# A change to a kernel

A Trainium2 kernel in raw Bass. Each change is traced through the code before it is run; then its result is given, and at the end why.

## The inputs

From the reference program:

~~~python
D_MODEL = 1024
BATCH = 1
SEQ = 512
DEPTH = 2
CHUNK = 64
N_MIXERS = 2
RWKV_HEAD = 64
RWKV_HEADS = D_MODEL // RWKV_HEAD
DECAY_LORA = 64
AAA_LORA = 64
MV_LORA = 32
GATE_LORA = 160
GN_EPS = 64e-5
CONV_WIDTH = 31
FFN_CONV_WIDTH = 3
D_FF = 2816
MEM_TOKENS = 256
XATTN_HEADS = 4
XATTN_HEAD_DIM = D_MODEL // XATTN_HEADS
NORM_EPS = 1e-6
LN_EPS = 1e-5
DEPTH_2 = 1
Q_BLOCK = 128
GLA_HEADS = 4
GLA_DK = 64
GLA_DV = 128
GLA_LOWRANK = 16
GLA_TAU = 16.0
FOX_HEADS = 8
FOX_HD = 64
CONV_W = 3
EPS = 1e-6
GLA_WIDTH = GLA_HEADS * GLA_DV
FOX_WIDTH = FOX_HEADS * FOX_HD
IN_SPLITS = (GLA_HEADS * GLA_DK, GLA_HEADS * GLA_DK, GLA_WIDTH, GLA_WIDTH, GLA_LOWRANK,
             FOX_WIDTH, FOX_WIDTH, FOX_WIDTH, FOX_HEADS, D_MODEL, D_MODEL)
IN_COLS = sum(IN_SPLITS)
IN_OFFSETS = tuple(int(v) for v in np.cumsum(IN_SPLITS)[:-1])
_drawn_inputs = setup_inputs
def setup_inputs(seed=0):
    out = dict(first_inputs(seed))
    for name, value in second_inputs(seed + 1).items():
        if name != "x":
            out[name + "_2"] = value
    return out
def setup_inputs(seed=0):
    import zlib
    import numpy as np
    out = dict(_drawn_inputs(seed))
    spreads = {}
    factors = {'mem_norm_g': 4.211,
     'norm_xattn_g': 6.365,
     'rwkv_w1': 2.908,
     'rwkv_w2': 2.832,
     'rwkv_ln_b': 3.326,
     'conv_b_in': 4.234,
     'conv_ln_b': 4.352,
     'conv_b_out': 2.736,
     'norm_mix_g_2': 3.566,
     'gla_alpha_b_2': 3.462,
     'gla_out_norm_g_2': 8.0,
     'fox_q_norm_g_2': 8.0,
     'fox_k_norm_g_2': 8.0,
     'gate_b_2': 3.801,
     'norm_ffn_g_2': 12.033,
     'conv_b_2': 16.646,
     'norm_final_g_2': 7.821}
    for name, (base, spread) in spreads.items():
        noise = np.random.default_rng([zlib.crc32(name.encode()), seed]).standard_normal(out[name].shape)
        drawn = base * np.exp(spread * noise) if base else spread * noise
        out[name] = __import__('jax').numpy.asarray(drawn.astype(out[name].dtype))
    for name, factor in factors.items():
        out[name] = (out[name] * factor).astype(out[name].dtype)
    return out
~~~

## The kernel

This version passes the check below. Parts that the changes do not touch are left out, as marked.

~~~python
from contextlib import ExitStack
import numpy as np
import concourse.bass as bass
from concourse import mybir
F32 = mybir.dt.float32
F32R = mybir.dt.float32r
ALU = mybir.AluOpType
ACT = mybir.ActivationFunctionType
AX = mybir.AxisListType
P = 128
D = 1024
KT = D // P
T = 512
MEM = 256
FF = 2816
FT = FF // P
# ... lines 17 to 20 left out
CONVW = 31
PETAPS = 7
# ... lines 23 to 35 left out
UNIT0 = {}
_u = 0
for _name, _n in STREAM:
    UNIT0[_name] = _u
# ... lines 40 to 92 left out
class Chain:
    def __init__(self, eng, sem):
        self.eng, self.sem, self.base, self.n, self.at = eng, sem, 0, 0, None
    def step(self, ins):
        ins.then_inc(self.sem, 1)
        self.n += 1
    def wait(self, back=0):
        v = self.base + self.n - back
        self.eng.wait_ge(self.sem, v if self.at is None else self.at + v)
    def enter(self, i, stride):
        self.base, self.n, self.at = self.base + self.n, 0, i * stride
    def leave(self, rounds, stride):
        assert self.n == stride, (self.n, stride)
        self.base, self.n, self.at = self.base + stride * rounds, 0, None
class Plan:
    def __init__(self):
        self.total, self.first = {}, {}
    def take(self, stage, **counts):
        for what, n in counts.items():
            self.first[stage, what] = self.total.get(what, 0)
            self.total[what] = self.first[stage, what] + n
    def norm(self, stage, split=True):
        n = KT if split else 0
        self.take(stage, sq=KT, rstd=1, split=n, val=n)
    def __call__(self, stage, what):
        return self.first[stage, what]
def build_program(nc, dram):
    plan = Plan()
    plan.norm("norm0", split=False)
    plan.take("norm0", total=1)
    for m in "wag":
        plan.take("mix" + m, split=KT, val=KT)
    plan.take("mid", split=1)
    plan.take("mixk", split=KT, val=KT)
    plan.take("gmid", split=2)
    for m in "rv":
        plan.take("mix" + m, split=KT, val=KT)
    plan.take("knorm", sq=KT)
    for stage, n in (("lora_in", 2), ("gate_in", 2), ("w2", 8), ("a2", 8), ("k", 8), ("r", 8), ("v", 8),
                     ("g2", 8), ("o", 8)):
        plan.take(stage, tile=n)
# ... lines 134 to 140 stand in the diff
            plan.norm("norm_conv")
            plan.take("norm_conv", total=1)
            plan.take("cin", tile=16)
            plan.norm("norm_mem1")
            plan.take("kv1", tile=12)
            plan.take("ln", sq=KT, rstd=1, split=KT)
            plan.take("cout", tile=8, x=KT)
# ... lines 148 to 155 stand in the diff
        plan.norm(f"norm_ffn{l}")
        plan.take(f"norm_ffn{l}", total=1)
        plan.take(f"up{l}", tile=2 * FT, split=FT, val=FT, conv=2 * FT)
        plan.take(f"down{l}", tile=8, x=KT)
    plan.take("norm_h", sq=2 * KT, rstd=1, split=KT, val=KT, total=1)
    plan.take("final", x=KT)
    plan.take("in2", tile=41)
    plan.take("fox_norm", sq=8)
    plan.take("gla", sq=4, split=4)
    plan.take("fox", split=4)
    plan.take("branch", tile=16, full=8, split=KT, val=KT)
    plan.take("out2", tile=8, x=KT)
    plan.norm("norm_ffn2")
    plan.take("norm_ffn2", total=1)
# ... lines 170 to 173 left out
    with ctx:
# ... lines 175 to 177 left out
        def at(name, shape, dtype, offset):
            assert offset + size(shape) <= nc.sbuf_usable_end, (name, offset)
            return nc.alloc_sbuf_tensor_at(name, shape, dtype, offset=offset)
# ... lines 181 to 202 left out
        sq = place("sq", [P, 2, T])
        rstd_at = cursor[0]
        rstd = place("rstd", [P, T])
        zone = cursor[0]
        ident, ones, blk64 = (common[:, j * P:(j + 1) * P] for j in range(3))
        b_eps, b_ln, b_gn, b_rn, b_q, b_eps2 = (eps[:, j:j + 1] for j in range(6))
        MU = {"r": 0, "w": 1, "k": 2, "v": 3, "a": 4, "g": 5}
        def x(k):
            return xt[:, k, 1:T + 1]
        def pc(name, k=0):
            c = k + PCOL[name]
            return par[:, c:c + 1] if isinstance(c, int) else par[:, bass.ds(c, 1)]
# ... lines 215 to 218 left out
        yx_at = cursor[0]
# ... lines 220 to 249 left out
        CC = both("c", [P, 4, CH])
        m_ac = c_core[:, 0:192]
        m_n16, m_a16, m_a32, m_a64 = (c_core[:, 192 + j * P:192 + (j + 1) * P] for j in range(4))
# ... lines 253 to 258 stand in the diff
        vals = place("vals", [P, KT, MEM])
        vtok = place("vtok", [P, 2, D])
        delta1 = place("delta1", [P, 2, T])
# ... lines 262 to 268 left out
        assert cursor[0] == yx_at
        cursor[0] = yx_at + 2048
# ... lines 271 to 285 left out
        gp = place("gp", [P, KT, T + CONVW - 1])
        diag = [place("diag1", [P, PETAPS, P])]
# ... lines 288 to 320 left out
        bank = [psum[:, i, :] for i in range(8)]
# ... lines 322 to 328 left out
        units_used = sem("units_used")
# ... lines 330 to 332 left out
        sq_ready, sq_used = sem("sq_ready"), sem("sq_used")
# ... lines 334 to 336 left out
        sum_mm, acc_ready = sem("sum_mm"), sem("acc_ready")
# ... lines 338 to 355 left out
        diag_ready, tap_mm, tap_ready = sem("diag_ready"), sem("tap_mm"), sem("tap_ready")
        pad_ready, glu_ready, u_ready, mean_mm, uc_ready = (
# ... lines 358 to 368 left out
        UC = SLOTS
        SC = 2
# ... lines 371 to 378 left out
        def count(r, per, n):
# ... lines 380 to 398 left out
        def _(pool):
# ... lines 400 to 402 left out
            with pool.Fori(0, UNITS // SLOTS) as i:
                for s in range(SLOTS):
                    pool.wait_ge(units_used, i * SLOTS + s + 1)
# ... lines 406 to 412 left out
        def _(pe):
            pe.sem_inc(units_used, UC)
            pe.sem_inc(sq_used, SC)
            pe.sem_inc(core_pe, NCPE)
            pe.sem_inc(bonus_mm, SC)
# ... lines 418 to 426 left out
            def part(stage, k):
                pe.wait_ge(lo_ready, plan(stage, "split") + k + 1 + SC)
            def dense(stage, source, hi, lo, n=T, units=None, skip=0, also=None):
                u0, t0 = UNIT0[stage] + skip, plan(stage, "tile") + skip
                with pe.Fori(0, (units or dict(STREAM)[stage]) // SLOTS) as i:
                    for s in range(SLOTS):
# ... lines 433 to 439 left out
                        mm.then_inc(units_used, 1)
                        if also:
                            also(i, s)
            def tile(stage, j, source, hi, lo):
                u, t = UNIT0[stage] + j, plan(stage, "tile") + j
                split_unit(u)
                free_bank(t)
                for k in range(KT):
# ... lines 448 to 456 stand in the diff
                    for s in range(4):
                        free_bank(i * 4 + (t0 + s))
                        for k in range(FT):
# ... lines 460 to 466 left out
                            if k % BLOCKS == BLOCKS - 1 or k == FT - 1:
                                mm.then_inc(units_used, 1)
            def norm_sum(stage, n=T):
                for k in range(KT):
                    pe.wait_ge(sq_ready, plan(stage, "sq") + k + 1)
                    pe.matmul(bank[4][:, 0:n], ones, sq[:, k % 2, 0:n], start=(k == 0),
                              stop=(k == KT - 1)).then_inc(sq_used, 1)
# ... lines 474 to 476 left out
            for j, m in enumerate("wa"):
# ... lines 478 to 481 left out
                mm.then_inc(units_used if j else tile_full, 1)
            for j in range(2):
# ... lines 484 to 489 left out
                mm.then_inc(units_used, 1)
            part("mid", 0)
            for stage in ("w2", "a2"):
                u, t0 = UNIT0[stage], plan(stage, "tile")
                split_unit(u)
                for j in range(KT):
                    free_bank(t0 + j)
                    product(bank[(t0 + j) % 4][:, :], u % SLOTS, j, midh[:, :], midl[:, :], True, True)\
                        .then_inc(units_used if j == KT - 1 else tile_full, 1)
# ... lines 499 to 628 left out
            def prepare(r, ahead, what, groups=(0, 1)):
                c = (parity(r) + ahead) % 2
                def ready(sem_, per, n):
# ... lines 632 to 664 left out
            for j in range(KT):
# ... lines 666 to 673 left out
                mm_.then_inc(units_used if j % 4 == 3 else tile_full, 1)
# ... lines 675 to 692 left out
            norm_sum("norm_mem0", MEM)
            dense("o", "post", acth, actl, units=4, skip=4)
            def values_by_token(l):
                for mt in range(2):
                    for c in range(2):
                        for j in range(4):
                            ins = pe.transpose(bank[4 + 2 * mt + c][:, j * P:(j + 1) * P],
                                               vals[:, 4 * c + j, mt * P:(mt + 1) * P], ident)
# ... lines 701 to 707 stand in the diff
                values_by_token(0)
            def attention(l):
                def scores(h):
                    for tt in range(4):
# ... lines 712 to 716 left out
                dense(f"q{l}", f"norm_x{l}", acth, actl, units=4)
# ... lines 718 to 720 left out
                dense(f"q{l}", f"norm_x{l}", acth, actl, units=4, skip=4)
# ... lines 722 to 748 left out
            def ffn(l):
                up, norm = f"up{l}", f"norm_ffn{l}"
                tile(up, 0, norm, acth, actl)
                norm_total(norm)
                dense(up, norm, acth, actl, units=2 * FT - 4, skip=1)
                for j in range(2 * FT - 3, 2 * FT):
                    tile(up, j, norm, acth, actl)
# ... lines 756 to 772 stand in the diff
                taps(2)
# ... lines 774 to 780 stand in the diff
                    pe.wait_ge(u_ready, k + 1)
                    ins = pe.matmul(bank[5][:, :], ones, ub[:, k, :], start=(k == 0), stop=(k == KT - 1))
                ins.then_inc(mean_mm, 1)
                norm_sum("ln")
                dense("cout", "ln", acth, actl)
                dense("kv1b", "norm_mem1", memh, meml, n=MEM)
                norm_total("norm_x1")
                pe.wait_ge(rstd_ready, plan("norm_x1", "rstd") + 1)
                pe.wait_ge(evacuated, plan("kv1b", "tile") + 4 + UC)
                values_by_token(1)
            def hybrid():
# ... lines 792 to 795 left out
                pe.matmul(bank[5][:, :], ones, acc_y[:, :], start=True, stop=True).then_inc(sum_mm, 1)
# ... lines 797 to 800 left out
                pe.wait_ge(rstd_ready, plan("norm_h", "rstd") + 1)
# ... lines 802 to 957 left out
        def _(act):
# ... lines 959 to 962 left out
            def square(stage, source, n=T, ready=None):
                with act.Fori(0, KT // 2) as i:
                    for s in range(2):
                        if ready:
                            ready(i * 2 + s)
                        act.wait_ge(sq_used, i * 2 + (plan(stage, "sq") + s + 1))
                        hold()
                        act.activation(sq[:, s, 0:n], source(i * 2 + s), ACT.Square).then_inc(sq_ready, 1)
            def rsqrt(stage, bias, n=T):
                act.wait_ge(sq_used, plan(stage, "sq") + KT + SC)
                chain.step(act.activation(rstd[:, 0:n], bank[4][:, 0:n], ACT.Ln, bias=bias, scale=1.0 / D))
                chain.wait()
                act.activation(rstd[:, 0:n], rstd[:, 0:n], ACT.Exp, scale=-0.5).then_inc(rstd_ready, 1)
            def x_is_ready(stage):
                return lambda k: act.wait_ge(x_ready, k + (plan(stage, "x") + 1 + SC))
            def mix_part(k, name):
                act.activation(parts[:, k, :], x(k), ACT.Identity,
                               scale=omu[:, bass.ds(k + MU[name] * KT, 1)]).then_inc(part_ready, 1)
# ... lines 981 to 994 left out
            def tile_seq(name, rounds=2):
                u0, t0 = UNIT0[name], plan(name, "tile")
                with act.Fori(0, rounds) as i:
                    for s in range(4):
                        act.wait_ge(units_used, i * 4 + (u0 + s + 1 + UC))
# ... lines 1000 to 1003 left out
            def deltas(stage, buf, per, bias=None, skip=0, count=8):
                t0, x0 = plan(stage, "tile"), plan(stage, "x") + skip
                with act.Fori(0, count // 4) as i:
                    for s in range(4):
                        act.wait_ge(units_used, i * (4 * per) + (UNIT0[stage] + (skip + s + 1) * per + UC))
                        act.wait_ge(x_ready, i * 4 + (x0 + s + 1))
# ... lines 1010 to 1022 stand in the diff
                                       bias=bias(i * 4 + s) if bias else 0.0).then_inc(evacuated, 1)
                        act.wait_ge(x_ready, i * 4 + (x0 + s + 1 + SC))
# ... lines 1025 to 1031 stand in the diff
                        act.wait_ge(val_ready, i * 4 + (v0 + s + 1))
                        hold()
                        act.activation(acth[:, i * 4 + s, :], tmp[:, (g0 + s) % 2, :], ACT.Identity).then_inc(hi_ready, 1)
            def total_rms(norm):
                act.wait_ge(sum_mm, plan(norm, "total") + 1)
                chain.step(act.activation(rstd[:, :], bank[4], ACT.Ln, bias=b_eps, scale=1.0 / D))
                chain.wait()
                act.activation(rstd[:, :], rstd[:, :], ACT.Exp, scale=-0.5).then_inc(rstd_ready, 1)
            for k in range(KT):
                act.wait_ge(x_in[k // 2], 16)
                act.wait_ge(sq_used, plan("norm0", "sq") + k + 1)
                act.activation(sq[:, k % 2, :], x(k), ACT.Square).then_inc(sq_ready, 1)
# ... lines 1044 to 1052 left out
            def reuse(stage):
                return lambda: act.wait_ge(units_used, UNIT0[stage] + dict(STREAM)[stage] + UC)
# ... lines 1055 to 1059 left out
            act.wait_ge(units_used, 1 + UC)
# ... lines 1061 to 1063 left out
            for j in range(2):
                act.wait_ge(units_used, 2 + j + UC)
                act.activation(gbuf[:, j, :], bank[2 + j][:, :], ACT.Sigmoid).then_inc(evacuated, 1)
            act.wait_ge(units_used, UNIT0["lora_in"] + 1 + UC)
            g0, v0 = plan("mixk", "split"), plan("mixk", "val")
            for n in range(4):
# ... lines 1070 to 1072 left out
                stage, bias, to, full = (("w2", "w0", "w", 2), ("a2", "a0", "a", 9))[n // 2]
# ... lines 1074 to 1090 left out
            for s in range(4):
                for j in (2 * s, 2 * s + 1):
                    act.wait_ge(sq_used, plan("knorm", "sq") + j + 1)
                    act.activation(sq[:, j % 2, :].rearrange("p (c t) -> p c t", t=CH),
                                   seq["k"][:, 8 * (j // 4):8 * (j // 4) + 8, j % 4, :], ACT.Square,
                                   scale=pc("k_k", j)).then_inc(sq_ready, 1)
# ... lines 1097 to 1199 left out
            for j in range(KT):
                if j % 4 == 3:
                    act.wait_ge(units_used, UNIT0["g2"] + j // 4 + 1 + UC)
# ... lines 1203 to 1207 left out
            def post_ln_(k):
                act.wait_ge(var_pe, k + 1)
                act.activation(grs[:, k, :], bank[2 + k % 4][:, :], ACT.Ln, bias=b_gn, scale=1.0 / CH).then_inc(post_ln, 1)
            for k in range(KT):
# ... lines 1212 to 1215 left out
                act.activation(sq[:, k % 2, :].rearrange("p (c t) -> p c t", t=CH),
                               seq["r"][:, 8 * half:8 * half + 8, q, :], ACT.Square).then_inc(post_sq, 1)
# ... lines 1218 to 1221 left out
            for k in range(KT):
                act.wait_ge(post_ln, k + 1)
                act.activation(grs[:, k, :], grs[:, k, :], ACT.Exp, scale=-0.5).then_inc(post_a, 1)
            for k in range(KT):
                act.wait_ge(val_ready, v0 + k + 1)
                act.activation(acth[:, k, :], tmp[:, (g0 + k) % 2, :], ACT.Identity).then_inc(hi_ready, 1)
            def memory_norm(l):
                stage = f"norm_mem{l}"
# ... lines 1230 to 1239 stand in the diff
                    for s in range(4):
                        act.wait_ge(units_used, i * 4 + (u0 + s + 1 + UC))
                        hold()
# ... lines 1243 to 1253 stand in the diff
                    act.wait_ge(vt_mm, 4 * l + j + 1)
                    act.activation(vtok[:, j // 2, (j % 2) * T:(j % 2 + 1) * T], bank[4 + j],
                                   ACT.Identity).then_inc(vt_ready, 1)
            def memory_side():
                evac("kv0", lambda k: keys[:, k, :], n=MEM, count=4)
                stream_norm(0)
                evac("kv0", lambda k: keys[:, k, :], n=MEM, count=4, skip=4)
                evac("kv0", lambda k: vals[:, k - 8, :], n=MEM, count=8, skip=8)
                values_by_token(0)
            def attention(l):
                def exps(h):
                    act.wait_ge(smax_ready, 4 * l + h + 1)
                    for tt in range(4):
                        ins = act.activation(prob[:, h % 2, tt, :],
                                             bank[4 + tt // 2][:, (tt % 2) * MEM:(tt % 2 + 1) * MEM], ACT.Exp,
                                             bias=snegm[:, h, tt:tt + 1], scale=1.0 / 16,
# ... lines 1270 to 1289 left out
            def ffn(l):
# ... lines 1291 to 1293 left out
                per = 2 if l < 2 else 1
                with act.Fori(0, FT // 2) as i:
                    for s in range(2):
                        act.wait_ge(conv_ready, i * (2 * per) + (c0 + per * s + 1 + UC))
# ... lines 1298 to 1308 left out
            def convolution():
                act.wait_ge(x_ready, plan("down0", "x") + KT + SC)
# ... lines 1311 to 1313 left out
                def gated(first, rounds):
                    u0, t0 = UNIT0["cin"] + 4 * first, plan("cin", "tile")
                    with act.Fori(0, rounds) as i:
                        for s in range(4):
                            k = i * 2 + (2 * first + s // 2)
                            act.wait_ge(units_used, i * 4 + (u0 + s + 1 + UC))
                            hold()
                            if s % 2:
                                ins = act.activation(glu[:, k, :], bank_of(t0 + s), ACT.Sigmoid,
                                                     bias=pc("conv_b_in", k + KT))
                            else:
                                ins = act.activation(gp[:, k, CONVW - 1:], bank_of(t0 + s), ACT.Identity,
                                                     bias=pc("conv_b_in", k))
                            ins.then_inc(evacuated, 1)
                gated(0, 1)
# ... lines 1329 to 1343 stand in the diff
                gated(1, 2)
                taps(2)
                high_part("norm_mem1", memh, MEM)
                diagonals(4)
                gated(3, 1)
# ... lines 1349 to 1355 stand in the diff
                g0 = plan("ln", "split")
                with act.Fori(0, KT // 2) as i:
                    for s in range(2):
# ... lines 1359 to 1362 left out
                        chain.step(act.activation(tmp[:, (g0 + s) % 2, :], ub[:, i * 2 + s, :], ACT.Silu,
                                                  bias=pc("conv_ln_b", i * 2 + s)))
                    for s in range(2):
                        chain.wait(1 - s)
# ... lines 1367 to 1374 left out
            def hybrid():
                act.wait_ge(x_ready, plan("down1", "x") + KT + SC)
                act.dma_start(hyb[:, :], dram["c_hybrid"]).then_inc(hyb_in, 16)
                act.dma_start(w2g[:, :], dram["w2g"]).then_inc(hyb_in, 16)
                act.wait_ge(sum_mm, plan("norm_h", "total") + 1)
                chain.step(act.activation(acc_x[:, :], bank[4], ACT.Ln, bias=b_eps, scale=1.0 / D))
                chain.step(act.activation(rstd[:, :], bank[5], ACT.Ln, bias=b_eps2, scale=1.0 / D))
                chain.wait(1)
                act.activation(acc_x[:, :], acc_x[:, :], ACT.Exp, scale=-0.5)
                chain.wait()
                act.activation(rstd[:, :], rstd[:, :], ACT.Exp, scale=-0.5).then_inc(rstd_ready, 1)
# ... lines 1386 to 1394 left out
                for p in range(2):
                    act.wait_ge(z_mm, p + 1)
                    act.activation(ls[:, p, :], bank[4 + p], ACT.Identity, bias=pc("gla_b", p)).then_inc(z_ready, 1)
# ... lines 1398 to 1414 left out
                def fox_rms(j):
# ... lines 1416 to 1420 left out
                    for s in range(2):
                        chain.wait(1 - s)
                        act.activation(frs[:, s, :], frs[:, s, :], ACT.Exp, bias=b_q if j < 4 else 0.0,
                                       scale=-0.5).then_inc(frs_ready, 1)
# ... lines 1425 to 1461 left out
                def fox_exps(h):
# ... lines 1463 to 1465 left out
                    for qt in range(4):
                        b, o = ((4, 0), (4, P), (5, 0), (6, 0))[qt]
                        n = (qt + 1) * P
                        ins = act.activation(fp[:, h % 2, FOX_OFF[qt]:FOX_OFF[qt] + n], bank[b][:, o:o + n], ACT.Exp,
                                             bias=fneg[:, h, qt:qt + 1], accum_out=fsum[:, h, qt:qt + 1])
# ... lines 1471 to 1494 left out
            def last_norm():
                total_rms("last")
                for k in range(0, KT, 2):
                    act.wait_ge(x_ready, plan("last", "x") + k + 2 + SC)
# ... lines 1499 to 1510 left out
        def _(dve):
            dve.sem_inc(x_ready, SC)
            dve.sem_inc(lo_ready, SC)
# ... lines 1514 to 1525 left out
            def normed(stage, source, gain, h=None, l=None, n=T):
                dve.wait_ge(rstd_ready, plan(stage, "rstd") + 1)
                with dve.Fori(0, KT // 2) as i:
                    for s in range(2):
                        dve.wait_ge(lo_ready, i * 2 + (plan(stage, "split") + s + 1))
                        dve.scalar_tensor_tensor(
                            out=tmp[:, (plan(stage, "split") + s) % 2, 0:n], in0=source(i * 2 + s),
                            scalar=gain(i * 2 + s), in1=rstd[:, 0:n], op0=mul, op1=mul).then_inc(val_ready, 1)
                    lows(stage, h or acth, l or actl, i, n)
            def residual(stage, buf, skip=0, count=KT):
                t0 = plan(stage, "tile") + skip
                with dve.Fori(0, count // 2) as i:
                    for s in range(2):
# ... lines 1539 to 1553 stand in the diff
                        dve.wait_ge(x_ready, i * 2 + (x0 + s + 1 + SC))
                        if gain:
                            dve.wait_ge(lo_ready, i * 2 + (g0 + s + 1))
                            dve.tensor_scalar(t_, xk, pc(gain[0], k + col), pc(gain[1], k) if n == 2 else None,
                                              mul, mul if n == 2 else ALU.bypass).then_inc(val_ready, 1)
                        for j, b in enumerate(acc):
                            dve.wait_ge(sq_ready, i * (2 * n) + (sq0 + n * s + j + 1))
                            dve.wait_ge(sq_used, i * (2 * n) + (sq0 + n * (s - 1) + j + 1 + SC))
                            dve.tensor_tensor(b[:, :], b[:, :], sq[:, (n * s + j) % 2, :], add).then_inc(sq_used, 1)
                        if gain:
                            dve.wait_ge(hi_ready, i * 2 + (g0 + s + 1))
                            dve.tensor_tensor(actl[:, k, :], t_, acth[:, k, :].bitcast(F32), sub).then_inc(lo_ready, 1)
# ... lines 1566 to 1574 left out
            chain.wait()
            for k in range(KT):
                dve.wait_ge(sq_ready, plan("norm0", "sq") + k + 1)
                dve.wait_ge(sq_used, plan("norm0", "sq") + k + SC)
                dve.tensor_tensor(rstd[:, :], rstd[:, :], sq[:, k % 2, :], add).then_inc(sq_used, 1)
# ... lines 1580 to 1586 left out
            def mix(m, name):
                stage = "mix" + name
                j = MU[name]
                if stage in after:
                    st = after[stage]
                    dve.wait_ge(units_used, UNIT0[st] + dict(STREAM)[st] + UC)
# ... lines 1593 to 1598 left out
                            dve.scalar_tensor_tensor(out=tmp[:, (plan(stage, "split") + s) % 2, :], in0=xt[:, k, 0:T],
                                                     scalar=pc("mu", k + j * KT), in1=parts[:, k, :], op0=mul,
                                                     op1=add).then_inc(val_ready, 1)
# ... lines 1602 to 1608 left out
                        chain.step(dve.tensor_scalar(tmp[:, (plan(stage, "split") + s) % 2, :],
                                                     xt[:, k, 1:T + 1],
                                                     omu[:, bass.ds(k + j * KT, 1)], None, mul))
# ... lines 1612 to 1735 left out
            def core_round(r, last=False):
# ... lines 1737 to 1775 left out
                for g in range(2):
# ... lines 1777 to 1779 left out
                    chain.wait()
# ... lines 1781 to 1800 left out
            for k in range(0, KT, 2):
                y_, v_ = ([seq_tile(n, k // 4, (k + s) % 4) for s in range(2)] for n in "rv")
                for s in range(2):
                    dve.wait_ge(post_a, k + s + 1)
                    chain.step(dve.scalar_tensor_tensor(out=y_[s], in0=y_[s], scalar=pc("ln_g", k + s),
                                                        in1=chunks(grs[:, k + s, :]), op0=mul, op1=mul))
                for s in range(2):
                    chain.wait(1)
                    chain.step(dve.scalar_tensor_tensor(out=y_[s], in0=y_[s], scalar=pc("ln_b", k + s),
                                                        in1=v_[s], op0=add, op1=add))
                for s in range(2):
                    chain.wait(1 - s)
                    dve.wait_ge(lo_ready, plan("post", "split") + k + s + 1)
                    dve.tensor_tensor(chunks(tmp[:, (plan("post", "split") + s) % 2, :]), y_[s],
                                      chunks(g_all[:, k + s, :]), mul).then_inc(val_ready, 1)
                lows("post", acth, actl, k // 2)
            dve.wait_ge(xagain_in, 16)
# ... lines 1818 to 1826 stand in the diff
                    dve.wait_ge(sc_mm, 4 * l + h + 1)
                    chain.step(dve.tensor_reduce(smax[:, h, :], psum[:, 4:6, :].rearrange(
                        "p b (a m) -> p (b a) m", m=MEM), AX.X, ALU.max))
                    chain.wait()
# ... lines 1831 to 1839 left out
                for h in range(4):
# ... lines 1841 to 1843 left out
                    chain.wait()
# ... lines 1845 to 1855 left out
            def ffn(l):
# ... lines 1857 to 1860 left out
                dve.wait_ge(rstd_ready, plan(f"norm_ffn{l}", "rstd") + 1)
                def scaled(i, s):
                    dve.wait_ge(units_used, i * 4 + (u0 + s + 1 + UC))
# ... lines 1864 to 1867 left out
                    dve.tensor_tensor(cu[:, s, 2:T + 2], bank_of(t0 + s), rstd[:, :], mul).then_inc(evacuated, 1)
# ... lines 1869 to 1871 left out
                with dve.Fori(0, FT // 2) as i:
                    chain.enter(i, 8)
                    for s in range(4):
                        col = (i * 2 + s // 2) * 3 + ((s % 2) * FT * 3 + l * 2 * FT * 3)
# ... lines 1876 to 1879 left out
                    for s in range(4):
                        col = (i * 2 + s // 2) * 3 + ((s % 2) * FT * 3 + l * 2 * FT * 3)
# ... lines 1882 to 1885 left out
                    for s in range(4):
                        col = (i * 2 + s // 2) * 3 + ((s % 2) * FT * 3 + l * 2 * FT * 3)
# ... lines 1888 to 1905 left out
            def convolution():
                normed("norm_conv", x, lambda k: pc("norm_mix_g", k + KT))
                chain.step(dve.memset(gp[:, :, 0:CONVW - 1], 0.0))
                chain.wait()
                t0 = plan("cin", "tile")
                def gate(k0, i=None):
                    for s in range(2):
# ... lines 1913 to 1916 left out
                        dve.tensor_tensor(u_, u_, glu[:, at_, :], mul).then_inc(glu_ready, 1)
                def convolve(k0, first, last, i=None):
                    for j in range(last, first - 1, -1):
                        for s in range(2):
                            k = (k0 + s) if i is None else i * 2 + (k0 + s)
                            if j < last or i is None:
                                chain.wait(1 if j > first or s == 0 else 0)
                            ins = dve.scalar_tensor_tensor(out=ub[:, k, :], in0=gp[:, k, j:j + T],
                                                           scalar=pc("conv_dw", k * CONVW + j), in1=ub[:, k, :],
                                                           op0=mul, op1=add)
                            if j > first:
                                chain.step(ins)
                            else:
                                ins.then_inc(u_ready, 1)
                gate(0)
                for s in range(2):
                    dve.wait_ge(glu_ready, s + 1)
                    chain.step(dve.tensor_scalar(ub[:, s, :], gp[:, s, CONVW - 1:], pc("conv_dw", s * CONVW + CONVW - 1),
                                                 pc("conv_dw_b", s), mul, add))
                convolve(0, 0, CONVW - 2)
                gate(2)
                memory_norm(1)
                stride = 2 * (CONVW - 1 - PETAPS)
                with dve.Fori(0, 2) as i:
                    chain.enter(i, stride)
                    gate(4, i)
                    dve.wait_ge(glu_ready, i * 2 + 4)
                    dve.wait_ge(tap_ready, i * 2 + 2)
# ... lines 1945 to 1951 stand in the diff
                    dve.scalar_tensor_tensor(out=ub[:, k, :], in0=bank[5], scalar=-1.0 / D, in1=ub[:, k, :],
                                             op0=mul, op1=add).then_inc(uc_ready, 1)
                dve.wait_ge(rstd_ready, plan("ln", "rstd") + 1)
                with dve.Fori(0, KT) as k:
                    dve.scalar_tensor_tensor(out=ub[:, k, :], in0=ub[:, k, :], scalar=pc("conv_ln_g", k),
                                             in1=rstd[:, :], op0=mul, op1=mul).then_inc(uc_ready, 1)
                with dve.Fori(0, KT // 2) as i:
                    lows("ln", acth, actl, i)
                residual_normed("cout", delta3, "norm_x1", None, [rstd])
            def norm_in_place(stage, gain):
                dve.wait_ge(rstd_ready, plan(stage, "rstd") + 1)
                with dve.Fori(0, KT) as k:
# ... lines 1964 to 1966 left out
            def hybrid():
                t0, u0 = plan("in2", "tile"), UNIT0["in2"]
                dve.wait_ge(rstd_ready, plan("norm_h", "rstd") + 1)
                def scaled(to, j):
                    dve.wait_ge(units_used, u0 + j + 1 + UC)
                    dve.tensor_tensor(to, bank_of(t0 + j), rstd[:, :], mul).then_inc(evacuated, 1)
# ... lines 1973 to 1982 left out
                chain.wait()
                chain.step(dve.tensor_tensor(ls[:, :, :], ls[:, :, :], le[:, :, :], sub))
                chain.wait()
# ... lines 1986 to 1989 left out
                chain.wait()
# ... lines 1991 to 2161 left out
def pack(i):
# ... lines 2163 to 2196 left out
    taps = lambda a, n: np.asarray(a, np.float32).reshape(a.shape[0], n, P).transpose(2, 1, 0).reshape(P, -1)
# ... lines 2198 to 2231 left out
~~~

## The check

Each version is built for the chip and then run in the instruction-level simulator with its race detector on. The run must end, and the outputs must be finite and agree with the reference within bounds. A version can fail by a data race, a semaphore race, a deadlock, NaN or inf, wrong values, a read of memory that it has not written, or a refusal by the build. The simulator fills memory that was never written with NaN and refuses most reads of bytes that still belong to an earlier tile. The race detector takes semaphore waits and drains, with what follows from them, as order. Queue order serves between TensorE's matmuls and transposes, except in the row-tile case below; on another engine it does not order a compute instruction's write after an earlier compute instruction's read, whatever the distance. It also counts as data races, when nothing orders them, two engines on one PSUM bank and 32-partition quadrant, reads included; two matmuls from different row tiles of one tiling mode into one bank and quadrant; and two Pool instructions in which different Q7 cores both read or both write the same 16 partitions, the cores being counted from each operand's start partition. A wait on an engine's compute instruction covers its earlier compute instructions. Most reads of SBUF or PSUM bytes last written under another tensor's name are refused, padding included.

## Change 1, to the kernel above

~~~diff
--- before.py
+++ after.py
@@ -134,7 +134,9 @@
     plan.take("g2", full=0)
     plan.total["full"] = 1 + 7 + 7 + 6
     plan.take("post", split=KT, val=KT)
+    plan.take("norm_x0", sq=4)
     plan.norm("norm_mem0")
+    plan.take("norm_x0b", sq=4)
     plan.take("o", x=KT)
     for l in range(2):
         if l == 1:
@@ -148,8 +150,11 @@
             plan.take("kv1b", tile=4)
         else:
             plan.take("kv0", tile=16)
-        plan.norm(f"norm_x{l}")
-        plan.take(f"norm_x{l}", total=1 if l else 0)
+        if l == 1:
+            plan.norm("norm_x1")
+        else:
+            plan.take("norm_x0", rstd=1, split=KT, val=KT)
+        plan.take(f"norm_x{l}", total=1)
         plan.take(f"q{l}", tile=8)
         plan.take(f"heads{l}", tile=8, split=8, full=8)
         plan.take(f"xo{l}", tile=8, x=KT)
@@ -253,6 +258,7 @@
         c_post = at("c_post", [P, 4, P], F32, yx_at)
         grs = at("grs", [P, KT, T], F32, zone)
         delta0 = at("delta0", [P, 2, T], F32, yx_at + 10240)
+        acc0 = at("acc0", [P, T], F32, yx_at + 14336)
         g_all = at("g_all", [P, KT, T], F32, zone + 16384)
         cursor[0] = zone
         keys = place("keys", [P, KT, MEM])
@@ -448,9 +454,9 @@
                     part(source, k)
                     ins = product(bank[t % 4][:, :], u % SLOTS, k, hi[:, k, :], lo[:, k, :], k == 0, k == KT - 1)
                 ins.then_inc(units_used, 1)
-            def norm_total(stage):
-                pe.wait_ge(sq_used, plan(stage, "sq") + KT + SC)
-                pe.matmul(bank[4][:, :], ones, rstd[:, :], start=True, stop=True).then_inc(sum_mm, 1)
+            def norm_total(stage, acc=rstd, squares=None):
+                pe.wait_ge(sq_used, (squares or plan(stage, "sq") + KT) + SC)
+                pe.matmul(bank[4][:, :], ones, acc[:, :], start=True, stop=True).then_inc(sum_mm, 1)
             def down(stage, source, hi, lo):
                 u0, t0 = UNIT0[stage], plan(stage, "tile")
                 with pe.Fori(0, 2) as i:
@@ -701,7 +707,7 @@
                         ins.then_inc(vt_mm, 1)
             def memory_side():
                 dense("kv0", "norm_mem0", memh, meml, n=MEM, units=4)
-                norm_sum("norm_x0")
+                norm_total("norm_x0", acc0, plan("norm_x0b", "sq") + 4)
                 dense("kv0", "norm_mem0", memh, meml, n=MEM, units=12, skip=4)
                 pe.wait_ge(rstd_ready, plan("norm_x0", "rstd") + 1)
                 pe.wait_ge(evacuated, plan("kv0", "tile") + 16 + UC)
@@ -756,17 +762,19 @@
                 down(f"down{l}", up, hidh, hidl)
             def convolution():
                 norm_total("norm_conv")
-                def taps(k0):
-                    for s in range(2):
-                        k = k0 + s
-                        pe.wait_ge(diag_ready, k - 1)
-                        pe.wait_ge(glu_ready, k + 1)
-                        if k >= 4:
-                            pe.wait_ge(tap_ready, k - 3)
-                        for j in range(PETAPS):
-                            ins = pe.matmul(bank[6 + s][:, :], diag[s][:, j, :], gp[:, k, j:j + T],
-                                            start=(j == 0), stop=(j == PETAPS - 1))
-                        ins.then_inc(tap_mm, 1)
+                def taps(k0, batches=1):
+                    for b in range(batches):
+                        for s in range(2):
+                            k = k0 + s
+                            pe.wait_ge(diag_ready, k - 1 + 2 * b)
+                            pe.wait_ge(glu_ready, k + 1)
+                            if k >= 4:
+                                pe.wait_ge(tap_ready, k - 3)
+                            for j in range(PETAPS):
+                                ins = pe.matmul(bank[6 + s][:, :], diag[s][:, j, :],
+                                                gp[:, k, b * PETAPS + j:b * PETAPS + j + T],
+                                                start=(b == 0 and j == 0), stop=(b == batches - 1 and j == PETAPS - 1))
+                            ins.then_inc(tap_mm, 1)
                 dense("cin", "norm_conv", acth, actl, units=4)
                 norm_sum("norm_mem1", MEM)
                 dense("cin", "norm_conv", acth, actl, units=8, skip=4)
@@ -774,7 +782,7 @@
                 dense("cin", "norm_conv", acth, actl, units=4, skip=12)
                 taps(4)
                 dense("kv1", "norm_mem1", memh, meml, n=MEM, units=8)
-                taps(6)
+                taps(6, 2)
                 dense("kv1", "norm_mem1", memh, meml, n=MEM, units=4, skip=8)
                 pe.wait_ge(rstd_ready, plan("norm_mem1", "rstd") + 1)
                 for k in range(KT):
@@ -1010,13 +1018,13 @@
                         hold()
                         act.activation(buf[:, s % 2, :], bank_of(t0 + s)[:, :], ACT.Identity,
                                        bias=bias(i * 4 + s) if bias else 0.0).then_inc(evacuated, 1)
-            def deltas_normed(stage, buf, per, norm, gain=None, split=True, bias=None):
-                t0, x0, sq0 = plan(stage, "tile"), plan(stage, "x"), plan(norm, "sq")
+            def deltas_normed(stage, buf, per, norm, gain=None, split=True, bias=None, skip=0, count=KT):
+                t0, x0, sq0 = plan(stage, "tile"), plan(stage, "x") + skip, plan(norm, "sq")
                 g0, v0 = (plan(norm, "split"), plan(norm, "val")) if split else (0, 0)
                 n = 2 if gain else 1
-                with act.Fori(0, 2) as i:
+                with act.Fori(0, count // 4) as i:
                     for s in range(4):
-                        act.wait_ge(units_used, i * (4 * per) + (UNIT0[stage] + (s + 1) * per + UC))
+                        act.wait_ge(units_used, i * (4 * per) + (UNIT0[stage] + (skip + s + 1) * per + UC))
                         act.wait_ge(x_ready, i * 4 + (x0 + s + 1))
                         hold()
                         act.activation(buf[:, s % 2, :], bank_of(t0 + s)[:, :], ACT.Identity,
@@ -1025,7 +1033,7 @@
                         for j in range(n):
                             act.wait_ge(sq_used, i * (4 * n) + (sq0 + n * s + j + 1))
                             hold()
-                            act.activation(sq[:, (n * s + j) % 2, :], x(i * 4 + s), ACT.Square,
+                            act.activation(sq[:, (n * s + j) % 2, :], x(i * 4 + (skip + s)), ACT.Square,
                                            scale=pc(gain, i * 4 + s) if j else 1.0).then_inc(sq_ready, 1)
                         if not split:
                             continue
@@ -1230,10 +1238,10 @@
                 square(stage, lambda k: mem[:, k, :], MEM)
                 rsqrt(stage, b_eps, MEM)
                 high_part(stage, memh, MEM)
-            deltas("o", delta0, 1, count=4)
+            deltas_normed("o", delta0, 1, "norm_x0", split=False, count=4)
             act.wait_ge(mem_in[0], 16)
             memory_norm(0)
-            deltas("o", delta0, 1, skip=4, count=4)
+            deltas_normed("o", delta0, 1, "norm_x0b", split=False, skip=4, count=4)
             def evac(stage, to, func=ACT.Identity, n=T, count=None, skip=0, bias=None):
                 u0, t0 = UNIT0[stage] + skip, plan(stage, "tile") + skip
                 with act.Fori(0, (count or dict(STREAM)[stage]) // 4) as i:
@@ -1243,11 +1251,7 @@
                         act.activation(to(i * 4 + skip + s), bank_of(t0 + s)[:, 0:n], func).then_inc(evacuated, 1)
             def stream_norm(l):
                 stage = f"norm_x{l}"
-                if l == 0:
-                    square(stage, x, ready=x_is_ready("o"))
-                    rsqrt(stage, b_eps)
-                else:
-                    total_rms(stage)
+                total_rms(stage)
                 high_part(stage, acth)
             def values_by_token(l):
                 for j in range(4):
@@ -1329,15 +1333,15 @@
                 act.wait_ge(mem_in[1], 16)
                 square("norm_mem1", lambda k: mem[:, k, :], MEM)
                 rsqrt("norm_mem1", b_eps, MEM)
-                def diagonals(k0):
+                def diagonals(k0, first=0):
                     for s in range(2):
                         for j in range(PETAPS):
                             ins = act.activation(diag[s][:, j, :], ident, ACT.Identity,
-                                                 scale=pc("conv_dw", (k0 + s) * CONVW + j))
+                                                 scale=pc("conv_dw", (k0 + s) * CONVW + first + j))
                         ins.then_inc(diag_ready, 1)
-                def taps(k0):
+                def taps(k0, batches=1):
                     for s in range(2):
-                        act.wait_ge(tap_mm, k0 + s - 1)
+                        act.wait_ge(tap_mm, k0 + s - 1 + 2 * (batches - 1))
                         act.activation(ub[:, k0 + s, :], bank[6 + s], ACT.Identity,
                                        bias=pc("conv_dw_b", k0 + s)).then_inc(tap_ready, 1)
                 diagonals(2)
@@ -1349,7 +1353,9 @@
                 taps(4)
                 diagonals(6)
                 evac("kv1", lambda k: keys[:, k, :], n=MEM, count=8)
-                taps(6)
+                act.wait_ge(tap_mm, 6)
+                diagonals(6, PETAPS)
+                taps(6, 2)
                 evac("kv1", lambda k: vals[:, k - 8, :], n=MEM, count=4, skip=8)
                 square("ln", lambda k: ub[:, k, :], ready=lambda k: act.wait_ge(uc_ready, k + 1))
                 rsqrt("ln", b_ln)
@@ -1539,15 +1545,16 @@
                         xk = xt[:, i * 2 + (skip + s), 1:T + 1]
                         dve.wait_ge(evacuated, i * 2 + (t0 + s + 1 + UC))
                         dve.tensor_tensor(xk, xk, buf[:, s, :], add).then_inc(x_ready, 1)
-            def residual_normed(stage, buf, norm, gain, acc, col=0):
-                t0, x0, sq0 = plan(stage, "tile"), plan(stage, "x"), plan(norm, "sq")
+            def residual_normed(stage, buf, norm, gain, acc, col=0, skip=0, count=KT):
+                t0, x0, sq0 = plan(stage, "tile") + skip, plan(stage, "x") + skip, plan(norm, "sq")
                 g0, n = plan(norm, "split") if gain else 0, len(acc)
-                for b in acc:
-                    chain.step(dve.memset(b[:, :], 0.0))
-                chain.wait()
-                with dve.Fori(0, KT // 2) as i:
+                if not skip:
+                    for b in acc:
+                        chain.step(dve.memset(b[:, :], 0.0))
+                    chain.wait()
+                with dve.Fori(0, count // 2) as i:
                     for s in range(2):
-                        k = i * 2 + s
+                        k = i * 2 + (skip + s)
                         xk, t_ = xt[:, k, 1:T + 1], tmp[:, (g0 + s) % 2, :]
                         dve.wait_ge(evacuated, i * 2 + (t0 + s + 1 + UC))
                         dve.tensor_tensor(xk, xk, buf[:, s, :], add).then_inc(x_ready, 1)
@@ -1818,9 +1825,9 @@
             def memory_norm(l):
                 dve.wait_ge(mem_in[l], 16)
                 normed(f"norm_mem{l}", lambda k: mem[:, k, :], lambda k: pc("mem_norm_g", k), memh, meml, MEM)
-            residual("o", delta0, count=4)
+            residual_normed("o", delta0, "norm_x0", None, [acc0], count=4)
             memory_norm(0)
-            residual("o", delta0, skip=4, count=4)
+            residual_normed("o", delta0, "norm_x0b", None, [acc0], skip=4, count=4)
             def attention(l):
                 normed(f"norm_x{l}", x, lambda k: pc("norm_xattn_g", k + l * KT))
                 def soft_max(h):
@@ -1945,7 +1952,7 @@
                     convolve(2, PETAPS, CONVW - 1, i)
                     chain.leave(2, stride)
                 dve.wait_ge(tap_ready, 6)
-                convolve(6, PETAPS, CONVW - 1)
+                convolve(6, 2 * PETAPS, CONVW - 1)
                 dve.wait_ge(mean_mm, 1)
                 with dve.Fori(0, KT) as k:
                     dve.wait_ge(u_ready, KT)
~~~

### Trace

1. The diff, hunk by hunk.
 - Plan: `norm_x0` takes sq=4 before `norm_mem0` (sq=8), and `norm_x0b` takes sq=4 after it. For l=0 only rstd, split, val and total are taken later.
 - SBUF: `acc0` [P,512] F32 at `yx_at + 14336`.
 - PE: `norm_total` gains `acc` and `squares`. `memory_side` calls it in place of `norm_sum("norm_x0")`. `taps` gains batches, touching banks 6 and 7, `diag`, `diag_ready` and `tap_mm`.
 - ACT: `deltas_normed` gains skip and count and replaces both `deltas("o")` calls, so squares now go into `sq`. `stream_norm` uses `total_rms`. `diagonals` and `taps` get a second batch for tiles 6 and 7.
 - DVE: `residual_normed` gains skip and count and replaces `residual("o")`, accumulating into `acc0`. The last `convolve` starts at tap 14.

2. Plan totals. Let Q be the sq total before these stages. Then `norm_x0` sq = Q, `norm_mem0` = Q+4 and `norm_x0b` = Q+12, ending at Q+16. Before, the two norms also used 8+8, so later stages keep their sq values. The second `take("norm_x0", ...)` does not name sq, so Q stays recorded. `total` is one larger, matched by one more `sum_mm` increment. The rstd order stays mem0, then x0.

3. Do the skip arguments agree? ACT, second half: `UNIT0 + (4+s+1)`, x0 = plan+4, `bank_of(t0+s)` where a shift of 4 is the same bank, and `x(4+s)`. DVE: t0+4, x0+4, k = i*2+4+s. For k=4 the DVE waits for evacuated t0+4+1+UC, and ACT has then made five evacuations. These agree.

4. Accumulation, first half. ACT square s waits for `sq_used` at Q+s+1. Since SC=2 is preloaded, that means Q+s-1 real increments. DVE add s waits for `sq_ready` Q+s+1 and `sq_used` Q+s+2, which is Q+s real increments, so the previous add is done. `acc0` is zeroed first under `chain.wait()`. In the second half no memset occurs, and DVE's first add waits for `sq_used` Q+12+2, so all eight memory squares are already used. That boundary closes.

5. The other boundary, from `norm_x0` to `norm_mem0`. Who increments `sq_used`? DVE does for squares Q..Q+3 (`add).then_inc(sq_used, 1)`). PE does for Q+4..Q+11, in `norm_sum`: `stop=(k == KT - 1)).then_inc(sq_used, 1)`. Can PE's first increment come before DVE's fourth?
 - ACT issues square s=3 into `sq[:,1]`, sq_ready = Q+4, then goes to `memory_norm(0)` after `mem_in[0]`, a load that says nothing of DVE's add.
 - `square` k=0 waits for `sq_used` at (Q+4)+0+0+1 = Q+5, or Q+3 real increments: DVE's first three adds. It writes `sq[:,0,0:256]`, sq_ready = Q+5.
 - PE `norm_sum("norm_mem0")` k=0 waits only for `sq_ready` Q+5, runs its matmul and increments `sq_used`.
 - DVE's fourth add needed sq_ready Q+4 and sq_used Q+5. It may still be running.
 Neither increment is ordered against the other.

6. Which wait can be met wrongly? ACT `square` k=1 waits for `sq_used` Q+6, that is Q+4 real increments. Three DVE adds plus either DVE's fourth add or PE's first matmul reach it. If PE's arrives first, ACT writes `sq[:,1,0:256]` while DVE's fourth add still reads `sq[:,1,:]`. The same wait therefore carries a semaphore ambiguity and, behind it, a data race.

7. Does another line close it? `norm_sum` has no wait on `sq_used`. DVE goes to its `mem_in` wait and `normed` only afterwards, which gates neither ACT's square nor PE. The x_ready wait before square 3 covers DVE's residual add, which precedes the fourth accumulation. PE's preceding tiles of `o` wait on other things. Lines 959-962 with `hold()` and the PE lines before `norm_sum` are left out. The printed lines contain no ordering. For comparison, before `norm_sum("norm_mem1")`, PE runs `norm_total("norm_conv")`, whose wait on `sq_used` covers all of DVE's adds. No such call stands before `norm_sum("norm_mem0")`. The suspicion stands.

8. Bank 4 and `acc0`. `norm_total("norm_x0", acc0, ...)` waits for Q+16+SC, after all DVE adds. ACT's Ln read of bank 4 for mem0 precedes its later squares on ACT, and those lead to the adds, so the overwrite of bank 4 is ordered. `acc0` starts exactly where `delta0` (4096 bytes from `yx_at + 10240`) ends and takes 2048 bytes. The other placements there are left out. Later tensors written after `norm_x0`'s rstd are after PE's read through `sum_mm`.

9. Convolution. PE for k=6,7 waits for `diag_ready` 5,6 in batch 0 and 7,8 in batch 1. ACT gives 2+2+2+2. ACT waits for `tap_mm` 6 before rewriting `diag`, and PE batch 0 ends at exactly 6. `taps(6, 2)` then waits for 7 and 8. PE has finished the eight kv1 units before `taps`, so ACT's evac does not block. Groups stay open in banks 6 and 7 separately, so the start of bank 7 clears no bits of bank 6; the Trainium skill, on PSUM, limits the clear to one bank. PE covers taps 0..13 and DVE 30..14, all 31 once.

10. Weighing. The convolution part, counts and `acc0` trace clean. The fault is at the hand-over of `sq_used` from DVE to PE: ACT's wait for Q+6 can be met by either unordered increment. The ambiguity exists on every schedule and is the cause of the possible overwrite of `sq[:,1]`, so a semaphore race is forecast ahead of a data race.

Verdict before the run: it fails with a semaphore race (chance of passing: 12 in 100).

### Result

The version failed with a semaphore race.

~~~text
SemaphoreRace: Activation (I-9235) waits for semaphore $124 sq_used >= 22, which can be met by DVE (I-13075) (incremented it to 22) and also by PE (I-2183) (incremented it to 23): on hardware the wait may pass after either.
~~~

## Trying a fix

Steps 5 and 6 found this. With Q = 16, Activation's wait for 22 is the Q+6 wait of `square` k=1; DVE's increment to 22 is the fourth `acc0` add, PE's to 23 the first memory matmul. PE must wait for DVE's four adds before it increments `sq_used`.

~~~diff
--- before.py
+++ after.py
@@ -697,4 +697,5 @@
             pe.wait_ge(post_ln, KT)
             dense("o", "post", acth, actl, units=4)
+            pe.wait_ge(sq_used, plan("norm_mem0", "sq") + SC)
             norm_sum("norm_mem0", MEM)
             dense("o", "post", acth, actl, units=4, skip=4)
~~~

The new wait asks for 20 + 2 = 22, which needs DVE's fourth add, so every PE increment comes after it and Activation's wait for 22 has one source. DVE's adds need only Activation's first four squares, which already precede PE's first memory matmul, so no cycle arises. The way back to DVE waits for all eight PE increments. The remaining risk is a second fault, chiefly `acc0` overlapping a left-out placement. Chance of passing: 80 in 100.

The patched version passed the check.

The pass confirms that ordering PE behind DVE's fourth add cures the race, with no deadlock and no refusal over `acc0`; the patched version was not run on a chip. It gives up the overlap of that add with PE's first memory matmul. Activation could instead wait for 22 before `memory_norm(0)`. "DVE's adds need only Activation's first four squares" is false: `dve.wait_ge(evacuated, ...)` also needs its evacuations, which precede the squares.

## Why change 1 failed

The message gives the rule: a wait must not be meetable by either of two unordered increments. Before the change the "o" halves made no squares, so PE retired those of both norms in queue order.

A chip is exposed too, though not run: the Trainium skill's overview calls unsynced concurrent access to the same memory a real hazard, and here ACT may rewrite `sq[:,1]` while DVE still reads it, spoiling `acc0`.

The trace in hindsight. Steps 5 and 6 decided it and hold. Step 7 rested partly on left-out lines: those before `norm_sum("norm_mem0", MEM)` and `hold()` are not printed, and the result settles that nothing there orders PE behind DVE's add. Its comparison with `norm_total("norm_conv")` before `norm_sum("norm_mem1", MEM)` holds. The patched version keeps the second tap batch and `acc0` and passes, which supports the counts of step 9 and the placement of step 8.

To carry over. When a change makes a second engine increment a shared counting semaphore, compute at each hand-over which increments can meet the waits around it, and check that the next engine's first increment, where a wait does not count it, is ordered after that wait or after the increments which the wait counts.
